# Reordering of tensor-engine and scalar-engine work around the convolution layer norm (value projections, output-projection half, early Sqrt)

A Trainium2 kernel in raw Bass, reviewed for correctness before it was run.

## The reference

~~~python
import jax, jax.numpy as jnp
from jax import lax
import numpy as np
D_MODEL = 1024
BATCH = 1
SEQ = 256
DEPTH = 1
CHUNK = 64
Q_BLOCK = 128
MEM_LEN = 256
D_MIX = D_MODEL
MLA_HEADS = 8
MLA_NOPE = 64
MLA_ROPE = 32
MLA_V = 64
MLA_WIDTH = MLA_HEADS * MLA_V
Q_LORA = 256
KV_LORA = 128
ROPE_THETA = 10000.0
CONV_CH = D_MIX - MLA_WIDTH
CONV_WIDTH = 31
IN_COLS = Q_LORA + KV_LORA + MLA_ROPE + 2 * CONV_CH
X_HEADS = 4
X_HEAD_DIM = D_MODEL // X_HEADS
N_EXPERTS = 32
TOP_K = 4
D_FF_EXPERT = D_MODEL
SWIGLU_LIMIT = 7.0
SWIGLU_ALPHA = 1.702
MOE_BLOCK = 256
NORM_EPS = 1e-5
MAX_OFFSET = 4096
kernel_name = "hybrid_mla_conformer_memxattn_moe"
def rmsnorm(x, g):
    xf = x.astype(jnp.float32)
    y = xf * lax.rsqrt(jnp.mean(xf * xf, axis=-1, keepdims=True) + NORM_EPS)
    return (y * g.astype(jnp.float32)).astype(x.dtype)
def layernorm(x, g, b):
    xf = x.astype(jnp.float32)
    mu = jnp.mean(xf, axis=-1, keepdims=True)
    var = jnp.mean(jnp.square(xf - mu), axis=-1, keepdims=True)
    y = (xf - mu) * lax.rsqrt(var + NORM_EPS)
    return (y * g.astype(jnp.float32) + b.astype(jnp.float32)).astype(x.dtype)
def rope_angles(pos):
    inv = ROPE_THETA ** (-jnp.arange(0, MLA_ROPE, 2, dtype=jnp.float32) / MLA_ROPE)
    ang = pos.astype(jnp.float32)[..., None] * inv
    return jnp.cos(ang), jnp.sin(ang)
def apply_rope(x, cos, sin):
    half = x.shape[-1] // 2
    x1 = x[..., :half].astype(jnp.float32)
    x2 = x[..., half:].astype(jnp.float32)
    return jnp.concatenate([x1 * cos - x2 * sin, x1 * sin + x2 * cos], axis=-1).astype(x.dtype)
def mla_attention(c_q, c_kv, k_rope_raw, pos, g_q, w_uq, g_kv, w_ukv):
    B, S, _ = c_q.shape
    q = (rmsnorm(c_q, g_q) @ w_uq).reshape(B, S, MLA_HEADS, MLA_NOPE + MLA_ROPE)
    q_nope, q_rope = q[..., :MLA_NOPE], q[..., MLA_NOPE:]
    kv = (rmsnorm(c_kv, g_kv) @ w_ukv).reshape(B, S, MLA_HEADS, MLA_NOPE + MLA_V)
    k_nope, v = kv[..., :MLA_NOPE], kv[..., MLA_NOPE:]
    cos, sin = rope_angles(pos)
    q_rope = apply_rope(q_rope, cos[:, :, None, :], sin[:, :, None, :])
    k_rope = apply_rope(k_rope_raw, cos, sin)
    scale = (MLA_NOPE + MLA_ROPE) ** -0.5
    chunk_id = jnp.arange(S) // CHUNK
    outs = []
    for blk in range(S // Q_BLOCK):
        q0, q1 = blk * Q_BLOCK, (blk + 1) * Q_BLOCK
        s = (jnp.einsum('bqhd,bkhd->bhqk', q_nope[:, q0:q1], k_nope[:, :q1])
             + jnp.einsum('bqhr,bkr->bhqk', q_rope[:, q0:q1], k_rope[:, :q1]))
        s = s.astype(jnp.float32) * scale
        mask = chunk_id[None, :q1] <= chunk_id[q0:q1, None]
        s = jnp.where(mask[None, None], s, -jnp.inf)
        p = jax.nn.softmax(s, axis=-1).astype(v.dtype)
        outs.append(jnp.einsum('bhqk,bkhd->bqhd', p, v[:, :q1]))
    return jnp.concatenate(outs, axis=1).reshape(B, S, MLA_WIDTH)
def conformer_conv(u, w_dw, b_dw, g_ln, b_ln):
    a, gate = u[..., :CONV_CH], u[..., CONV_CH:]
    z = a * jax.nn.sigmoid(gate)
    z = lax.conv_general_dilated(
        z, w_dw[:, None, :], window_strides=(1,), padding=[(CONV_WIDTH - 1, 0)],
        dimension_numbers=('NWC', 'WIO', 'NWC'), feature_group_count=CONV_CH) + b_dw
    return jax.nn.silu(layernorm(z, g_ln, b_ln))
def memory_cross_attention(h, mem_n, w_xq, w_xkv, w_xo):
    B, S, _ = h.shape
    M = mem_n.shape[1]
    q = (h @ w_xq).reshape(B, S, X_HEADS, X_HEAD_DIM)
    kv = (mem_n @ w_xkv).reshape(B, M, 2, X_HEADS, X_HEAD_DIM)
    k, v = kv[:, :, 0], kv[:, :, 1]
    s = jnp.einsum('bqhd,bmhd->bhqm', q, k).astype(jnp.float32) * (X_HEAD_DIM ** -0.5)
    p = jax.nn.softmax(s, axis=-1).astype(v.dtype)
    o = jnp.einsum('bhqm,bmhd->bqhd', p, v).reshape(B, S, D_MODEL)
    return o @ w_xo
def moe_ffn(h, w_router, b_router, w_up, b_up, w_down, b_down):
    B, S, D = h.shape
    N = B * S
    t = h.reshape(N, D)
    logits = (t @ w_router + b_router).astype(jnp.float32)
    top_val, top_idx = lax.top_k(logits, TOP_K)
    gates = jax.nn.softmax(top_val, axis=-1)
    A = N * TOP_K
    flat_e = top_idx.reshape(A)
    flat_tok = jnp.repeat(jnp.arange(N, dtype=jnp.int32), TOP_K)
    flat_g = gates.reshape(A)
    order = jnp.argsort(flat_e)
    se = flat_e[order]
    counts = jnp.bincount(flat_e, length=N_EXPERTS)
    start = jnp.cumsum(counts) - counts
    padded = (counts + MOE_BLOCK - 1) // MOE_BLOCK * MOE_BLOCK
    pend = jnp.cumsum(padded)
    pstart = pend - padded
    dest = pstart[se] + (jnp.arange(A) - start[se])
    P = A + N_EXPERTS * MOE_BLOCK
    nb = P // MOE_BLOCK
    slot_tok = jnp.full((P,), N, dtype=jnp.int32).at[dest].set(flat_tok[order])
    slot_gate = jnp.zeros((P,), jnp.float32).at[dest].set(flat_g[order])
    blk_e = jnp.minimum(jnp.searchsorted(pend, jnp.arange(nb) * MOE_BLOCK, side='right'),
                        N_EXPERTS - 1)
    t_pad = jnp.concatenate([t, jnp.zeros((1, D), t.dtype)], axis=0)
    def expert_block(args):
        tok, e = args
        xb = t_pad[tok]
        up = xb @ w_up[e] + b_up[e]
        glu, lin = up[:, :D_FF_EXPERT], up[:, D_FF_EXPERT:]
        glu = jnp.minimum(glu, SWIGLU_LIMIT)
        lin = jnp.clip(lin, -SWIGLU_LIMIT, SWIGLU_LIMIT)
        act = glu * jax.nn.sigmoid(SWIGLU_ALPHA * glu) * (lin + 1)
        return act @ w_down[e] + b_down[e]
    y = lax.map(expert_block, (slot_tok.reshape(nb, MOE_BLOCK), blk_e))
    y = y.reshape(P, D) * slot_gate[:, None].astype(y.dtype)
    out = jax.ops.segment_sum(y, slot_tok, num_segments=N + 1)[:N]
    return out.reshape(B, S, D)
def setup_inputs(seed: int = 0) -> dict:
    key = jax.random.key(seed)
    ks = jax.random.split(key, 32)
    f32 = jnp.float32
    L = DEPTH
    def w(k, shape, fan_in):
        return jax.random.normal(k, shape, f32) * (fan_in ** -0.5)
    def gain(k, shape):
        return 1.0 + 0.02 * jax.random.normal(k, shape, f32)
    def bias(k, shape):
        return 0.01 * jax.random.normal(k, shape, f32)
    x = jax.random.normal(ks[0], (BATCH, SEQ, D_MODEL), f32)
    mem = jax.random.normal(ks[1], (BATCH, MEM_LEN, D_MODEL), f32)
    offs = jax.random.randint(ks[2], (BATCH, 1), 0, MAX_OFFSET, dtype=jnp.int32)
    positions = offs + jnp.arange(SEQ, dtype=jnp.int32)[None, :]
    return {
        "x": x,
        "mem": mem,
        "positions": positions,
        "g_mix": gain(ks[3], (L, D_MODEL)),
        "w_in": w(ks[4], (L, D_MODEL, IN_COLS), D_MODEL),
        "g_q": gain(ks[5], (L, Q_LORA)),
        "w_uq": w(ks[6], (L, Q_LORA, MLA_HEADS * (MLA_NOPE + MLA_ROPE)), Q_LORA),
        "g_kv": gain(ks[7], (L, KV_LORA)),
        "w_ukv": w(ks[8], (L, KV_LORA, MLA_HEADS * (MLA_NOPE + MLA_V)), KV_LORA),
        "w_dw": w(ks[9], (L, CONV_WIDTH, CONV_CH), CONV_WIDTH),
        "b_dw": bias(ks[10], (L, CONV_CH)),
        "g_conv_ln": gain(ks[11], (L, CONV_CH)),
        "b_conv_ln": bias(ks[12], (L, CONV_CH)),
        "w_out": w(ks[13], (L, D_MIX, D_MODEL), D_MIX),
        "g_xattn": gain(ks[14], (L, D_MODEL)),
        "g_mem": gain(ks[15], (L, D_MODEL)),
        "w_xq": w(ks[16], (L, D_MODEL, D_MODEL), D_MODEL),
        "w_xkv": w(ks[17], (L, D_MODEL, 2 * D_MODEL), D_MODEL),
        "w_xo": w(ks[18], (L, D_MODEL, D_MODEL), D_MODEL),
        "g_ffn": gain(ks[19], (L, D_MODEL)),
        "w_router": w(ks[20], (L, D_MODEL, N_EXPERTS), D_MODEL),
        "b_router": bias(ks[21], (L, N_EXPERTS)),
        "w_up": w(ks[22], (L, N_EXPERTS, D_MODEL, 2 * D_FF_EXPERT), D_MODEL),
        "b_up": bias(ks[23], (L, N_EXPERTS, 2 * D_FF_EXPERT)),
        "w_down": w(ks[24], (L, N_EXPERTS, D_FF_EXPERT, D_MODEL), D_FF_EXPERT),
        "b_down": bias(ks[25], (L, N_EXPERTS, D_MODEL)),
        "g_final": gain(ks[26], (D_MODEL,)),
    }
def reference(x, mem, positions, g_mix, w_in, g_q, w_uq, g_kv, w_ukv, w_dw, b_dw,
              g_conv_ln, b_conv_ln, w_out, g_xattn, g_mem, w_xq, w_xkv, w_xo,
              g_ffn, w_router, b_router, w_up, b_up, w_down, b_down, g_final):
    o1 = Q_LORA
    o2 = o1 + KV_LORA
    o3 = o2 + MLA_ROPE
    for l in range(DEPTH):
        h = rmsnorm(x, g_mix[l])
        u = h @ w_in[l]
        y_mla = mla_attention(u[..., :o1], u[..., o1:o2], u[..., o2:o3], positions,
                              g_q[l], w_uq[l], g_kv[l], w_ukv[l])
        y_conv = conformer_conv(u[..., o3:], w_dw[l], b_dw[l], g_conv_ln[l], b_conv_ln[l])
        x = x + jnp.concatenate([y_mla, y_conv], axis=-1) @ w_out[l]
        x = x + memory_cross_attention(rmsnorm(x, g_xattn[l]), rmsnorm(mem, g_mem[l]),
                                       w_xq[l], w_xkv[l], w_xo[l])
        x = x + moe_ffn(rmsnorm(x, g_ffn[l]), w_router[l], b_router[l],
                        w_up[l], b_up[l], w_down[l], b_down[l])
    return rmsnorm(x, g_final)
_drawn_inputs = setup_inputs
def setup_inputs(seed=0):
    import zlib
    import numpy as np
    out = dict(_drawn_inputs(seed))
    spreads = {}
    factors = {'g_q': 4.188,
     'g_kv': 5.365,
     'b_conv_ln': 20.251,
     'g_xattn': 24.73,
     'b_up': 34.028,
     'b_down': 39.333,
     'g_final': 7.86,
     'b_dw': 8.0,
     'g_conv_ln': 7.451,
     'g_mem': 3.831,
     'g_ffn': 3.937,
     'b_router': 7.729}
    for name, (base, spread) in spreads.items():
        noise = np.random.default_rng([zlib.crc32(name.encode()), seed]).standard_normal(out[name].shape)
        drawn = base * np.exp(spread * noise) if base else spread * noise
        out[name] = __import__('jax').numpy.asarray(drawn.astype(out[name].dtype))
    for name, factor in factors.items():
        out[name] = (out[name] * factor).astype(out[name].dtype)
    return out
~~~

## The kernel before

This version passed the check below.

Parts that the change does not touch are left out, as marked.

~~~python
import numpy as np
import concourse.bass as bass
from concourse import mybir
from contextlib import ExitStack
D = 1024
T = 256
M = 256
P = 128
KT = D // P
TT = T // P
CHUNK = 64
HEADS, NOPE, ROPE, VDIM = 8, 64, 32, 64
QK = NOPE + ROPE
Q_LORA, KV_LORA = 256, 128
CONV, TAPS = 512, 31
CT = CONV // P
CONV_V = 3
TOK_COLS = Q_LORA + KV_LORA + ROPE
IN_COLS = TOK_COLS + 2 * CONV
XH, XD = 4, 256
E, TOPK, FF = 32, 4, 1024
CAP = 64
LIMIT, ALPHA = 7.0, 1.702
EPS = 1e-5
ROPE_THETA = 10000.0
MASKED = -1e30
TURN = E // 4 + 1
ABSENT = 4096.0
SLAB = 2 * D
NVEC = 15 + 4 * KT
BANK = 512
def trunk_jobs():
    jobs = [("vec", "v", "v")]
    jobs += [(f"hT{i}", "v", "v") for i in range(4)]
    jobs += [(f"u{t}", "v", "v") for t in range(2)]
    jobs += [(f"cv{c}", "a", "v") for c in range(4)]
    jobs += [(f"mT{i}", "a", "a") for i in range(4)]
    jobs += [(f"xk{i}", "a", "a") for i in range(2)]
    jobs += [("cqT", "v", "v"), ("ckvT", "v", "v"), ("krT", "a", "a")]
    jobs += [(f"q{t}{h}", "a", "a") for t in range(2) for h in range(2)]
    jobs += [(f"kn{i}", "a", "a") for i in range(4)]
    jobs += [(f"v{t}", "a", "a") for t in range(2)]
    jobs += [(f"qT{i}", "a", "a") for i in range(4)]
    jobs += [(f"s0{i}", "v", "v") for i in range(2)]
    jobs += [(f"s1{i}", "v", "v") for i in range(4)]
    jobs += [(f"xk{i}", "a", "a") for i in range(2, 4)]
    jobs += [(f"pT0{i}", "a", "a") for i in range(2)]
    jobs += [(f"pT1{i}", "a", "a") for i in range(4)]
    jobs += [(f"o{t}", "v", "v") for t in range(2)]
    jobs += [("xv0", "a", "a")]
    jobs += [(f"oT{t}", "v", "v") for t in range(2)]
    jobs += [("mean", "v", "v"), ("xv1", "a", "a"), ("var", "a", "v"), ("xv2", "a", "a")]
    jobs += [(f"w{t}{n}", "v", "v") for t in range(2) for n in range(2)]
    jobs += [("h2T00", "v", "v"), ("h2T01", "v", "v"), ("h2T10", "v", "v"), ("h2T11", "v", "v")]
    jobs += [(f"xq{i}", "a", "a") for i in range(4)]
    jobs += [(f"xs{t}{g}", "v", "v") for t in range(2) for g in range(2)]
    jobs += [("xv3", "a", "a")]
    jobs += [(f"xp{t}{g}", "a", "a") for t in range(2) for g in range(2)]
    jobs += [(f"xo{i}", "a", "a") for i in range(4)]
    jobs += [(f"wo{t}{n}", "v", "v") for t in range(2) for n in range(2)]
    jobs += [(f"tT{t}{i}", "v", "v") for t in range(2) for i in range(2)]
    jobs += [("lg0", "v", "v"), ("lg1", "v", "v")]
    jobs += [("count", "v", "v"), ("rank", "v", "v"), ("meta", "v", "v"), ("gT", "a", "a")]
    return jobs
def build_program(nc, x, mem, positions, g_mix, w_in, g_q, w_uq, g_kv, w_ukv, w_dw, b_dw, g_conv_ln,
                  b_conv_ln, w_out, g_xattn, g_mem, w_xq, w_xkv, w_xo, g_ffn, w_router, b_router,
                  w_up, b_up, w_down, b_down, g_final, out):
    fp32, i32, u32 = mybir.dt.float32, mybir.dt.int32, mybir.dt.uint32
    ALU = mybir.AluOpType
    ACT = mybir.ActivationFunctionType
    AX = mybir.AxisListType
    ctx = ExitStack()
    with ctx:
        def sb(name, cols, dt=fp32):
            return ctx.enter_context(nc.sbuf_tensor(name, [P, cols], dt))
        def sem(name):
            return ctx.enter_context(nc.semaphore(name))
        ring = sb("ring", 20 * SLAB)
        def slab(i, n=1):
            return ring[:, i * SLAB:(i + n) * SLAB]
        def carve(base, sizes):
            found = {}
            for name, n in sizes:
                found[name] = (base, n)
                base += n
            return found, base
        w_in_sb = ring[:, 0:KT * IN_COLS].rearrange("p (k n) -> p k n", k=KT)
        low, end = carve(KT * IN_COLS, [
            ("uq", 2 * HEADS * QK), ("ukv", HEADS * (NOPE + VDIM)), ("cqT", 2 * T), ("ckvT", T),
            ("krow", TT * QK), ("mask", TT * T), ("vrow1", P), ("vrow2", P), ("sg", 2 * T), ("trig", 2 * TT * 16)])
        assert end <= 8 * SLAB
        high, end = carve(8 * SLAB, [
            ("u", TT * TOK_COLS), ("qtok", TT * HEADS * QK), ("KT", HEADS * T), ("qT", HEADS * T),
            ("V", TT * HEADS * VDIM), ("S0", HEADS * P), ("S1", HEADS * T), ("PT0", HEADS * P),
            ("PT1", HEADS * T), ("z", CT * (TAPS - 1 + T)), ("acc", CT * T),
            ("freq", 16), ("pos", 2 * TT)])
        assert end <= 16 * SLAB
        def part(name):
            base, n = low[name] if name in low else high[name]
            return ring[:, base:base + n]
        uq_sb = part("uq").rearrange("p (k n) -> p k n", k=2)
        ukv_sb = part("ukv").rearrange("p (h n) -> p h n", h=HEADS)
        cqT = part("cqT").rearrange("p (k t) -> p k t", k=2)
        ckvT = part("ckvT")
        krow = part("krow").rearrange("p (a n) -> p a n", a=TT)
        mask = part("mask").rearrange("p (a k) -> p a k", a=TT)
        vrow1, vrow2 = part("vrow1"), part("vrow2")
        sg = part("sg").rearrange("p (a t) -> p a t", a=2)
        trig = part("trig").rearrange("p (f a j) -> p f a j", f=2, a=TT)
        u_tok = part("u").rearrange("p (a n) -> p a n", a=TT)
        q_tok = part("qtok").rearrange("p (a h n) -> p a h n", a=TT, h=HEADS)
        KTs = part("KT").rearrange("p (h t) -> p h t", h=HEADS)
        qTs = part("qT").rearrange("p (h t) -> p h t", h=HEADS)
        Vs = part("V").rearrange("p (a n) -> p a n", a=TT)
        S0 = part("S0").rearrange("p (h k) -> p h k", h=HEADS)
        S1 = part("S1").rearrange("p (h k) -> p h k", h=HEADS)
        PT0 = part("PT0").rearrange("p (h q) -> p h q", h=HEADS)
        PT1 = part("PT1").rearrange("p (h a q) -> p h a q", h=HEADS, a=TT)
        z = part("z").rearrange("p (c t) -> p c t", c=CT)
        acc = part("acc").rearrange("p (c t) -> p c t", c=CT)
        o_tok = part("S0").rearrange("p (a n) -> p a n", a=TT)
        rtmp = part("S1")[:, 0:4 * HEADS * 16].rearrange("p (i h j) -> p i h j", i=4, h=HEADS)
# ... lines 123 to 129 left out
        wk_sb = slab(16, 4).rearrange("p (k n) -> p k n", k=KT)
        wout_sb = slab(16, 4).rearrange("p (k n) -> p k n", k=KT)
        wv_sb = slab(0, 4).rearrange("p (k n) -> p k n", k=KT)
        wxq_sb = slab(4, 4).rearrange("p (k n) -> p k n", k=KT)
# ... lines 134 to 140 left out
        hT = buf_f[:, :].rearrange("p (k t) -> p k t", k=KT)
        yT = hT
        conv_prod = buf_f[:, D:2 * D].rearrange("p (i t) -> p i t", i=4)
        h2T = hT
# ... lines 145 to 170 left out
        newton = sb("newton", 2)
        scrap = sb("scrap", 4)
        eps = sb("eps", 1)
        freq = part("freq")
        pos_i = part("pos")[:, 0:TT].bitcast(i32)
# ... lines 176 to 198 left out
        COMBINE = (6, 7, 4, 5)
        rt = buf_m
        banks = [ctx.enter_context(nc.psum_tensor(f"bank{i}", [P, BANK], fp32)) for i in range(8)]
        full = {"v": sem("psum_full_for_vector"), "a": sem("psum_full_for_scalar")}
        drained = {"v": sem("psum_drained_by_vector"), "a": sem("psum_drained_by_scalar")}
        JOBS = trunk_jobs()
# ... lines 205 to 209 left out
        NDRAIN = {s: sum(1 for j in JOBS if j[2] == s) for s in "va"}
# ... lines 211 to 230 left out
        ROOTS = ["x", "mem", "cq", "ckv", "var", "x1", "x2", "out0", "out1"]
# ... lines 232 to 296 left out
        def _(sp):
# ... lines 298 to 322 left out
            wait_drained(sp, "xk3")
            sp.dma_start(wout_sb, w_out[0].rearrange(kp, p=P)).then_inc(loaded["wout"], 16)
            wait_drained(sp, "s13")
            w_xq_v = w_xq[0].rearrange(kp, p=P)
# ... lines 327 to 350 left out
            for h in range(2):
                sp.dma_start(y_sb[h * 64:h * 64 + E, :], b_down[0, :, h * BANK:(h + 1) * BANK]).then_inc(loaded["bdown"], 16)
            load_down(0)
            sp.wait_ge(rows_ready, TT)
# ... lines 355 to 389 left out
        def _(pool):
            g = nc.gpsimd
            steps = [0]
            def done(ins):
                steps[0] += 1
                ins.then_inc(const_ready, 1)
                pool.wait_ge(const_ready, steps[0])
            done(g.memset(eps[:, :], EPS))
            done(g.memset(ident[:, :], 0.0))
            done(g.affine_select(out=ident[:, :], in_=ident[:, :], compare_op=ALU.not_equal, fill=1.0,
# ... lines 400 to 469 left out
        N_CONST = 9 + 17 + 1 + 3 + 2
        @block.scalar
        def _(act):
# ... lines 473 to 478 left out
            def root(dst, src, n):
                a.activation(dst, src, ACT.Sqrt, bias=eps[:, 0:1], scale=1.0 / n).then_inc(root_ready, 1)
            def drain(job, ins):
                ins.then_inc(drained["a"], 1)
            act.wait_ge(const_ready, 1)
            a.activation(scrap[:, 0:1], eps[:, 0:1], ACT.Sqrt)
            for i in range(TT):
                act.wait_ge(loaded[f"x{i}"], 16)
# ... lines 487 to 510 left out
                a.activation(sg[:, c % 2, :], bank_of(job)[:, T:2 * T], ACT.Sigmoid).then_inc(gate_sig, 1)
            gate_job(0)
            gate_job(1)
            wait_drained(act, "vec")
            for i in range(4):
                job = f"mT{i}"
                wait_full(act, job)
                b = bank_of(job)
                link(a.activation(mT[:, 2 * i, :], b[:, 0:T], ACT.Copy, scale=gm_sb[:, 2 * i:2 * i + 1]))
                drain(job, a.activation(mT[:, 2 * i + 1, :], b[:, T:2 * T], ACT.Copy,
                                        scale=gm_sb[:, 2 * i + 1:2 * i + 2]))
            gate_job(2)
            gate_job(3)
            act.wait_ge(cq_squares, 4)
            root(roots[:, 4:6], stat[:, 4:6], Q_LORA)
            root(roots[:, 6:8], stat[:, 6:8], KV_LORA)
            def key_job(i):
                job = f"xk{i}"
                wait_full(act, job)
                drain(job, a.activation(kTm[:, 2 * i:2 * i + 2, :].rearrange("p k m -> p (k m)"),
                                        bank_of(job)[:, :], ACT.Copy))
            def value_job(i):
                job = f"xv{i}"
                n, t = divmod(i, 2)
                wait_full(act, job)
                drain(job, a.activation(vm[:, n, t * BANK:(t + 1) * BANK], bank_of(job)[:, :], ACT.Copy))
            key_job(0)
            key_job(1)
            wait_full(act, "krT")
            drain("krT", a.activation(KTs[NOPE:QK, :, :],
                                      bank_of("krT")[NOPE:QK, 0:T].unsqueeze(1).broadcast_to([ROPE, HEADS, T]), ACT.Copy))
            for t in range(TT):
                for h in range(2):
                    job = f"q{t}{h}"
                    wait_full(act, job)
                    drain(job, a.activation(q_tok[:, t, 4 * h:4 * h + 4, :].rearrange("p h n -> p (h n)"),
                                            bank_of(job)[:, 0:4 * QK], ACT.Copy))
            for i in range(4):
                job = f"kn{i}"
                wait_full(act, job)
                drain(job, a.activation(KTs[0:NOPE, 2 * i:2 * i + 2, :].rearrange("p h t -> p (h t)"),
                                        bank_of(job)[0:NOPE, :], ACT.Copy))
            for t in range(TT):
                job = f"v{t}"
                wait_full(act, job)
                drain(job, a.activation(Vs[:, t, :], bank_of(job)[:, :], ACT.Copy))
            for i in range(4):
                job = f"qT{i}"
                wait_full(act, job)
                drain(job, a.activation(qTs[0:QK, 2 * i:2 * i + 2, :].rearrange("p h t -> p (h t)"),
                                        bank_of(job)[0:QK, :], ACT.Copy))
            act.wait_ge(s_ready, 1)
            a.activation(part("S0"), part("S0"), ACT.Exp, scale=float(QK) ** -0.5).then_inc(e_ready, 1)
            act.wait_ge(s_ready, 2)
            a.activation(part("S1"), part("S1"), ACT.Exp, scale=float(QK) ** -0.5).then_inc(e_ready, 1)
            key_job(2)
            key_job(3)
            for i in range(2):
                job = f"pT0{i}"
                wait_full(act, job)
                drain(job, a.activation(PT0[:, 4 * i:4 * i + 4, :].rearrange("p h q -> p (h q)"),
                                        bank_of(job)[:, :], ACT.Copy))
            for i in range(4):
                job = f"pT1{i}"
                wait_full(act, job)
                drain(job, a.activation(PT1[:, 2 * i:2 * i + 2].rearrange("p h a q -> p (h a q)"),
                                        bank_of(job)[:, :], ACT.Copy))
            value_job(0)
            wait_drained(act, "mean")
            a.activation(sq4, acc, ACT.Square).then_inc(zsq_ready, 1)
            value_job(1)
            wait_full(act, "var")
            root(rstd_t, bank_of("var")[:, 0:T], 1)
            act.wait_ge(ln_ready, CT)
            a.activation(sq4, acc, ACT.Sigmoid).then_inc(lnsig_ready, 1)
            value_job(2)
            for t in range(TT):
                wait_drained(act, f"w{t}1")
                a.activation(slab(13)[:, t * D:(t + 1) * D], xs[:, t, :], ACT.Square,
                             accum_out=stat[:, 8 + t:9 + t]).then_inc(x1_squares, 1)
            act.wait_ge(x1_squares, TT)
            root(roots[:, 8:10], stat[:, 8:10], D)
            for i in range(4):
                job = f"xq{i}"
                wait_full(act, job)
                drain(job, a.activation(qT2[:, 2 * i:2 * i + 2, :].rearrange("p k t -> p (k t)"),
                                        bank_of(job)[:, :], ACT.Copy))
            act.wait_ge(x1_scale, 1)
            for t in range(TT):
                wait_drained(act, f"xs{t}1")
                v = px[:, t].rearrange("p h m -> p (h m)")
                a.activation(v, v, ACT.Exp, scale=stat[:, 8 + t:9 + t]).then_inc(xe_ready, 1)
            value_job(3)
            for t in range(TT):
                for g in range(2):
                    job = f"xp{t}{g}"
                    wait_full(act, job)
                    drain(job, a.activation(ptx[:, 2 * g:2 * g + 2, :, t * P:(t + 1) * P],
                                            bank_of(job)[:, :].rearrange("p (h a q) -> p h a q", h=2, a=2), ACT.Copy))
            for i in range(4):
                job = f"xo{i}"
                wait_full(act, job)
                drain(job, a.activation(oT2[:, 2 * i:2 * i + 2, :].rearrange("p k t -> p (k t)"),
                                        bank_of(job)[:, :], ACT.Copy))
            a.activation(scrap[:, 1:2], eps[:, 0:1], ACT.Sqrt)
            for t in range(TT):
                wait_drained(act, f"wo{t}1")
                a.activation(rows[:, t].rearrange("p k q -> p (k q)"), xs[:, t, :], ACT.Square,
                             accum_out=stat[:, 10 + t:11 + t]).then_inc(x2_squares, 1)
            act.wait_ge(x2_squares, TT)
            root(roots[:, 10:12], stat[:, 10:12], D)
            a.activation(scrap[:, 2:3], eps[:, 0:1], ACT.Exp)
            act.wait_ge(x2_scale, 1)
            for t in range(TT):
                a.activation(rows[:, t].rearrange("p k q -> p (k q)"), xs[:, t, :], ACT.Copy,
                             scale=stat[:, 10 + t:11 + t]).then_inc(rows_normed, 1)
            act.wait_ge(top_ready, 1)
            a.activation(stat[:, 16:16 + TT * TOPK], stat[:, 16:16 + TT * TOPK], ACT.Exp).then_inc(topexp_ready, 1)
            wait_full(act, "gT")
            a.activation(PT2[:, 0:P], bank_of("gT")[:, 0:P], ACT.Copy).then_inc(pt_copied, 1)
            drain("gT", a.activation(PT2[:, P:T], bank_of("gT")[:, P:T], ACT.Copy))
            a.activation(scrap[:, 0:1], eps[:, 0:1], ACT.Copy).then_inc(y_ready, 1)
            wait_drained(act, "meta")
            def gathered(b):
                act.wait_ge(g_full, b + 1)
                a.activation(G_sb, banks[4][:, :], ACT.Copy).then_inc(g_copied, 1)
            def gathered_columns(b):
                act.wait_ge(x_full, b + 1)
                a.activation(xg.rearrange("p (h c) s -> p c h s", h=2),
                             banks[2][:, :].rearrange("p (c h s) -> p c h s", c=4, h=2), ACT.Copy).then_inc(xg_ready, 1)
            gathered(0)
            gathered_columns(0)
            with act.Fori(0, E) as e:
                extra = act.value_load(meta_i[0:1, bass.ds(e, 1)], min_val=0, max_val=T // CAP - 1)
                first = act.value_load(meta_i[0:1, bass.ds(e + E, 1)], min_val=0, max_val=E + T * TOPK // CAP)
                with act.Fori(0, act.snap(extra + 1)) as r:
                    b = act.snap(first + r)
                    a.activation(scrap[:, 3:4], eps[:, 0:1], ACT.Sigmoid)
                    act.wait_ge(up_steps, b * KT + KT)
                    a.activation(U_sb[:, :, 0:64].rearrange("p j q -> p q j"),
                                 banks[0][:, :].rearrange("p (q j) -> p q j", j=KT), ACT.Copy).then_inc(u_by_a, 1)
                    for i in range(2):
                        act.wait_ge(glu_ready, b * 2 + (i + 1))
                        a.activation(sig[:, 4 * i:4 * i + 4, :], A_sb[:, 4 * i:4 * i + 4, 0, :], ACT.Sigmoid,
                                     scale=ALPHA).then_inc(sig_ready, 1)
                    act.wait_ge(pt_full, b + 2)
# ... lines 657 to 664 left out
            last_r = act.value_load(meta_i[0:1, E - 1:E], min_val=0, max_val=T // CAP - 1)
            a.activation(scrap[:, 1:2], eps[:, 0:1], ACT.Sqrt)
            for t in range(TT):
                act.wait_ge(y_added, act.snap((last_b + last_r) * 4 + (7 + 2 * t)))
# ... lines 669 to 673 left out
        def _(dve):
# ... lines 675 to 718 left out
            ROUND = 12582912.0
# ... lines 720 to 814 left out
            for t in range(TT):
                wait_full(dve, f"oT{t}")
                free(f"oT{t}", v.tensor_copy(yT[:, 0:4, t * P:(t + 1) * P],
                                             bank_of(f"oT{t}")[:, :].rearrange("p (k q) -> p k q", k=4)))
            conv_taps(range(24, TAPS))
            dve.wait_ge(conv_step, conv_n[0])
            wait_full(dve, "mean")
            free("mean", v.tensor_tensor(acc, acc, bank_of("mean")[:, 0:T].unsqueeze(1).broadcast_to([P, CT, T]), ALU.subtract))
            wait_drained(dve, "mean")
            wait_root(dve, "var")
            link(v.reciprocal(rstd_t, rstd_t))
            q = part("PT0")[:, 0:T]
            link(v.tensor_tensor(q, rstd_t, rstd_t, ALU.mult))
            free("var", v.scalar_tensor_tensor(q, bank_of("var")[:, 0:T], EPS, q, ALU.add, ALU.mult))
            wait_drained(dve, "var")
            link(v.tensor_scalar(q, q, -0.5, 1.5, ALU.mult, ALU.add))
            link(v.tensor_tensor(rstd_t, rstd_t, q, ALU.mult))
# ... lines 832 to 835 left out
            dve.wait_ge(lnsig_ready, 1)
            v.tensor_tensor(yT[:, 4:8, :], acc, sq4, ALU.mult).then_inc(yconv_ready, 1)
            def channels(jobs, t, dst, gain):
                for i in range(2):
# ... lines 840 to 844 left out
            for t in range(TT):
                for n in range(2):
                    job = f"w{t}{n}"
                    wait_full(dve, job)
                    s = xs[:, t, n * BANK:(n + 1) * BANK]
                    free(job, v.tensor_tensor(s, bank_of(job)[:, :], s, ALU.add))
            channels("h2T", 0, h2T, gx_sb)
# ... lines 852 to 868 left out
            for t in range(TT):
                for n in range(2):
                    job = f"wo{t}{n}"
                    wait_full(dve, job)
                    s = xs[:, t, n * BANK:(n + 1) * BANK]
                    free(job, v.tensor_tensor(s, bank_of(job)[:, :], s, ALU.add))
            channels("tT", 0, tT, gf_sb)
# ... lines 876 to 939 left out
            v.tensor_copy(gates2[:, :, 64:64 + E], gate).then_inc(gates_ready, 1)
            v.tensor_copy(newton[:, 0:1], eps[:, 0:1]).then_inc(y_added, 1)
            wait_drained(dve, "meta")
            dve.wait_ge(loaded["bup"], 32)
            def add_up(b):
                for t in range(TT):
                    for n in range(2):
                        dve.wait_ge(c_full, b * 4 + (2 * t + n + 1))
                        s = xs[:, t, n * BANK:(n + 1) * BANK]
                        v.tensor_tensor(s, banks[COMBINE[2 * t + n]][:, :], s, ALU.add).then_inc(y_added, 1)
            def onehot(b):
# ... lines 951 to 990 left out
        def _(pe):
# ... lines 992 to 1034 left out
            def key_job(i):
# ... lines 1036 to 1042 left out
                end(f"xk{i}", ins)
            def value_job(i):
                b = begin(f"xv{i}")
                a, n = divmod(i, 2)
                pe.wait_ge(loaded["wv"], 16)
                for k in range(KT):
                    ins = t_.matmul(b[:, :], mT[:, k, a * P:(a + 1) * P], wv_sb[:, k, n * BANK:(n + 1) * BANK],
                                    start=k == 0, stop=k == KT - 1)
                end(f"xv{i}", ins)
# ... lines 1052 to 1074 left out
                    for k in range(2):
                        ins = t_.matmul(b[:, 0:4 * QK], cqT[:, k, t * P:(t + 1) * P],
                                        uq_sb[:, k, h * 4 * QK:(h + 1) * 4 * QK], start=k == 0, stop=k == 1)
                    end(f"q{t}{h}", ins)
            wait_drained(pe, "ckvT")
            pe.wait_ge(loaded["ukv"], 16)
            for i in range(4):
                b = begin(f"kn{i}")
                for h in range(2):
                    ins = t_.matmul(b[0:NOPE, h * T:(h + 1) * T], ukv_sb[:, 2 * i + h, 0:NOPE], ckvT, start=True, stop=True)
                end(f"kn{i}", ins)
            for t in range(TT):
                b = begin(f"v{t}")
                end(f"v{t}", t_.matmul(b[:, :], ckvT[:, t * P:(t + 1) * P], ukv_sb[:, :, NOPE:], start=True, stop=True))
            pe.wait_ge(q_ready, TT)
            for i in range(4):
                b = begin(f"qT{i}")
                for h in range(2):
                    for a in range(TT):
                        ins = t_.transpose(b[0:QK, h * T + a * P:h * T + (a + 1) * P], q_tok[:, a, 2 * i + h, :], ident[:, :])
                end(f"qT{i}", ins)
            wait_drained(pe, "qT3")
            wait_drained(pe, "kn3")
            for i in range(2):
                b = begin(f"s0{i}")
                for h in range(4):
                    ins = t_.matmul(b[:, h * P:(h + 1) * P], qTs[0:QK, 4 * i + h, 0:P], KTs[0:QK, 4 * i + h, 0:P],
                                    start=True, stop=True)
                end(f"s0{i}", ins)
            for i in range(4):
                b = begin(f"s1{i}")
                for h in range(2):
                    ins = t_.matmul(b[:, h * T:(h + 1) * T], qTs[0:QK, 2 * i + h, P:T], KTs[0:QK, 2 * i + h, :],
                                    start=True, stop=True)
                end(f"s1{i}", ins)
            key_job(2)
            key_job(3)
            pe.wait_ge(e_ready, 1)
            for i in range(2):
                b = begin(f"pT0{i}")
                for h in range(4):
                    ins = t_.transpose(b[:, h * P:(h + 1) * P], S0[:, 4 * i + h, :], ident[:, :])
                end(f"pT0{i}", ins)
            pe.wait_ge(e_ready, 2)
            for i in range(4):
                b = begin(f"pT1{i}")
                for h in range(2):
                    for a in range(2):
                        ins = t_.transpose(b[:, (2 * h + a) * P:(2 * h + a + 1) * P],
                                           S1[:, 2 * i + h, a * P:(a + 1) * P], ident[:, :])
                end(f"pT1{i}", ins)
            wait_drained(pe, "pT13")
            for t in range(TT):
                b = begin(f"o{t}")
                for h in range(HEADS):
                    for a in range(t + 1):
                        lhs = PT0[:, h, :] if t == 0 else PT1[:, h, a, :]
                        ins = t_.matmul(b[:, h * VDIM:(h + 1) * VDIM], lhs, Vs[:, a, h * VDIM:(h + 1) * VDIM],
                                        start=a == 0, stop=a == t)
                end(f"o{t}", ins)
            value_job(0)
            wait_drained(pe, "o1")
            for t in range(TT):
                b = begin(f"oT{t}")
                for k in range(4):
                    ins = t_.transpose(b[:, k * P:(k + 1) * P], o_tok[:, t, k * P:(k + 1) * P], ident[:, :])
                end(f"oT{t}", ins)
            pe.wait_ge(loaded["wout"], 16)
            wait_drained(pe, "oT1")
            wb = {(t, n): begin(f"w{t}{n}") for t in range(TT) for n in range(2)}
            for t in range(TT):
                for n in range(2):
                    for k in range(4):
                        t_.matmul(wb[t, n][:, :], yT[:, k, t * P:(t + 1) * P], wout_sb[:, k, n * BANK:(n + 1) * BANK],
                                  start=k == 0, stop=False)
            b = begin("mean")
            pe.wait_ge(const_ready, N_CONST)
            pe.wait_ge(conv_step, TAPS * CONV_V)
            pe.wait_ge(conv_pool_step, TAPS * (CT - CONV_V))
            for c in range(CT):
                ins = t_.matmul(b[:, 0:T], mean_w[:, :], acc[:, c, :], start=c == 0, stop=c == CT - 1)
            end("mean", ins)
            value_job(1)
            b = begin("var")
            pe.wait_ge(zsq_ready, 1)
            for c in range(CT):
                ins = t_.matmul(b[:, 0:T], mean_w[:, :], sq4[:, c, :], start=c == 0, stop=c == CT - 1)
            end("var", ins)
            value_job(2)
            pe.wait_ge(yconv_ready, 1)
            for t in range(TT):
                for n in range(2):
                    for k in range(4, KT):
                        ins = t_.matmul(wb[t, n][:, :], yT[:, k, t * P:(t + 1) * P], wout_sb[:, k, n * BANK:(n + 1) * BANK],
                                        start=False, stop=k == KT - 1)
                    end(f"w{t}{n}", ins)
            def residual_transposes(jobs, t):
                for i in range(2):
                    b = begin(f"{jobs}{t}{i}")
                    for k in range(4):
                        at = (4 * i + k) * P
                        ins = t_.transpose(b[:, k * P:(k + 1) * P], xs[:, t, at:at + P], ident[:, :])
                    end(f"{jobs}{t}{i}", ins)
            wait_drained(pe, "w01")
            residual_transposes("h2T", 0)
            wait_drained(pe, "w11")
            residual_transposes("h2T", 1)
            for i in range(4):
                b = begin(f"xq{i}")
                for j in range(2):
                    for k in range(KT):
                        wait_drained(pe, f"h2T1{k // 4}")
                        pe.wait_ge(loaded[f"wxq{k // 4}"], 16)
                        at = (2 * i + j) * P
                        ins = t_.matmul(b[:, j * T:(j + 1) * T], wxq_sb[:, k, at:at + P], h2T[:, k, :],
                                        start=k == 0, stop=k == KT - 1)
                end(f"xq{i}", ins)
            for t in range(TT):
                for g in range(2):
                    b = begin(f"xs{t}{g}")
                    for h in range(2):
                        wait_drained(pe, f"xq{2 * g + h}")
                        for k in range(2):
                            c = 2 * (2 * g + h) + k
                            ins = t_.matmul(b[:, h * M:(h + 1) * M], qT2[:, c, t * P:(t + 1) * P], kTm[:, c, :],
                                            start=k == 0, stop=k == 1)
                    end(f"xs{t}{g}", ins)
            value_job(3)
            for t in range(TT):
                pe.wait_ge(px_ready, t + 1)
                for g in range(2):
                    b = begin(f"xp{t}{g}")
                    for h in range(2):
                        for a in range(2):
                            ins = t_.transpose(b[:, (2 * h + a) * P:(2 * h + a + 1) * P],
                                               px[:, t, 2 * g + h, a * P:(a + 1) * P], ident[:, :])
                    end(f"xp{t}{g}", ins)
            wait_drained(pe, "xp11")
            wait_drained(pe, "xv3")
            for i in range(4):
                b = begin(f"xo{i}")
                for j in range(2):
                    for a in range(2):
                        c = 2 * i + j
                        ins = t_.matmul(b[:, j * T:(j + 1) * T], vm[:, a, c * P:(c + 1) * P], ptx[:, c // 2, a, :],
                                        start=a == 0, stop=a == 1)
                end(f"xo{i}", ins)
            pe.wait_ge(loaded["wxo"], 16)
            for t in range(TT):
                for n in range(2):
                    b = begin(f"wo{t}{n}")
                    for k in range(KT):
                        wait_drained(pe, f"xo{k // 2}")
                        ins = t_.matmul(b[:, :], oT2[:, k, t * P:(t + 1) * P], wxo_sb[:, k, n * BANK:(n + 1) * BANK],
                                        start=k == 0, stop=k == KT - 1)
                    end(f"wo{t}{n}", ins)
            wait_drained(pe, "wo01")
            residual_transposes("tT", 0)
            wait_drained(pe, "wo11")
# ... lines 1234 to 1243 left out
            b = begin("count")
            t_.matmul(b[0:E, 0:1], pick[:, 0, :], ones[:, 0:1], start=True, stop=False)
            end("count", t_.matmul(b[0:E, 0:1], pick[:, 1, :], ones[:, 0:1], start=False, stop=True))
            b = begin("rank")
            t_.matmul(b[:, 0:E], before[:, :], pick[:, 0, :], start=True, stop=True)
            t_.matmul(b[:, E:2 * E], ones[:, :], pick[:, 0, :], start=True, stop=False)
            end("rank", t_.matmul(b[:, E:2 * E], before[:, :], pick[:, 1, :], start=False, stop=True))
            b = begin("meta")
            wait_drained(pe, "count")
# ... lines 1253 to 1280 left out
            with pe.Fori(0, E // 2) as pair:
                for odd in range(2):
# ... lines 1283 to 1286 left out
                    with pe.Fori(0, pe.snap(extra + 1)) as r:
                        n = pe.snap(first + r)
                        pe.wait_ge(xg_ready, n + 1)
                        for k in range(KT):
                            pe.wait_ge(slab_in[up0 + k], pair * 16 + 16)
                            w = slab(up0 + k)
                            for c in range(2):
                                for h in range(2):
                                    ins = t_.matmul(banks[c][h * 64:(h + 1) * 64, :], xg[:, k, :],
                                                    w[:, h * FF + c * BANK:h * FF + (c + 1) * BANK],
                                                    start=k == 0, stop=k == KT - 1)
                            ins.then_inc(up_steps, 1)
# ... lines 1299 to 1316 left out
                        for j in range(KT):
# ... lines 1318 to 1325 left out
                            for h in range(2):
                                ins = t_.matmul(banks[5][h * 64:(h + 1) * 64, :], actT[:, j, :], w[:, h * BANK:(h + 1) * BANK],
                                                start=j == 0, stop=j == KT - 1)
                            if j % 2 == 1:
# ... lines 1330 to 1336 left out
_INS = ['x', 'mem', 'positions', 'g_mix', 'w_in', 'g_q', 'w_uq', 'g_kv', 'w_ukv', 'w_dw', 'b_dw', 'g_conv_ln',
        'b_conv_ln', 'w_out', 'g_xattn', 'g_mem', 'w_xq', 'w_xkv', 'w_xo', 'g_ffn', 'w_router', 'b_router',
        'w_up', 'b_up', 'w_down', 'b_down', 'g_final']
def kernel(**inputs):
    import concourse.bacc as bacc
    from concourse.bass_utils import run_bass_kernel_spmd
    nc = bacc.Bacc("TRN2", target_bir_lowering=False, num_devices=1)
    arrays, args = {}, []
    for name in _INS:
        a = np.ascontiguousarray(inputs[name])
        arrays[f"in_{name}_dram"] = a
        args.append(nc.dram_tensor(f"in_{name}_dram", a.shape, mybir.dt.from_np(a.dtype), kind="ExternalInput").ap())
    args.append(nc.dram_tensor("out_dram", (1, T, D), mybir.dt.float32, kind="ExternalOutput").ap())
# ... lines 1350 to 1353 left out
~~~

## The change

The layer norm of the convolution branch is a chain across engines: mean on the tensor engine, subtract on the vector engine, square and root on the scalar engine. The change takes the second memory-value projection `xv1` off that chain by issuing it after `var` on both the tensor and scalar engines. One attention half of the output projection, `attention_half(1, 1)`, now fills the tensor engine's wait between `mean` and `var`. A dummy Sqrt ahead of `wait_full(act, "var")` is meant to bring in the Sqrt table while the variance is still being computed.

~~~diff
--- before.py
+++ after.py
@@ -48,9 +48,9 @@
     jobs += [(f"pT1{i}", "a", "a") for i in range(4)]
     jobs += [(f"o{t}", "v", "v") for t in range(2)]
     jobs += [("xv0", "a", "a")]
     jobs += [(f"oT{t}", "v", "v") for t in range(2)]
-    jobs += [("mean", "v", "v"), ("xv1", "a", "a"), ("var", "a", "v"), ("xv2", "a", "a")]
+    jobs += [("mean", "v", "v"), ("var", "a", "v"), ("xv1", "a", "a"), ("xv2", "a", "a")]
     jobs += [(f"w{t}{n}", "v", "v") for t in range(2) for n in range(2)]
     jobs += [("h2T00", "v", "v"), ("h2T01", "v", "v"), ("h2T10", "v", "v"), ("h2T11", "v", "v")]
     jobs += [(f"xq{i}", "a", "a") for i in range(4)]
     jobs += [(f"xs{t}{g}", "v", "v") for t in range(2) for g in range(2)]
@@ -577,13 +577,14 @@
                                         bank_of(job)[:, :], ACT.Copy))
             value_job(0)
             wait_drained(act, "mean")
             a.activation(sq4, acc, ACT.Square).then_inc(zsq_ready, 1)
-            value_job(1)
+            a.activation(scrap[:, 3:4], eps[:, 0:1], ACT.Sqrt)
             wait_full(act, "var")
             root(rstd_t, bank_of("var")[:, 0:T], 1)
             act.wait_ge(ln_ready, CT)
             a.activation(sq4, acc, ACT.Sigmoid).then_inc(lnsig_ready, 1)
+            value_job(1)
             value_job(2)
             for t in range(TT):
                 wait_drained(act, f"w{t}1")
                 a.activation(slab(13)[:, t * D:(t + 1) * D], xs[:, t, :], ACT.Square,
@@ -1141,26 +1142,29 @@
                 end(f"oT{t}", ins)
             pe.wait_ge(loaded["wout"], 16)
             wait_drained(pe, "oT1")
             wb = {(t, n): begin(f"w{t}{n}") for t in range(TT) for n in range(2)}
-            for t in range(TT):
-                for n in range(2):
-                    for k in range(4):
-                        t_.matmul(wb[t, n][:, :], yT[:, k, t * P:(t + 1) * P], wout_sb[:, k, n * BANK:(n + 1) * BANK],
-                                  start=k == 0, stop=False)
+            def attention_half(t, n):
+                for k in range(4):
+                    t_.matmul(wb[t, n][:, :], yT[:, k, t * P:(t + 1) * P], wout_sb[:, k, n * BANK:(n + 1) * BANK],
+                              start=k == 0, stop=False)
+            attention_half(0, 0)
+            attention_half(0, 1)
+            attention_half(1, 0)
             b = begin("mean")
             pe.wait_ge(const_ready, N_CONST)
             pe.wait_ge(conv_step, TAPS * CONV_V)
             pe.wait_ge(conv_pool_step, TAPS * (CT - CONV_V))
             for c in range(CT):
                 ins = t_.matmul(b[:, 0:T], mean_w[:, :], acc[:, c, :], start=c == 0, stop=c == CT - 1)
             end("mean", ins)
-            value_job(1)
+            attention_half(1, 1)
             b = begin("var")
             pe.wait_ge(zsq_ready, 1)
             for c in range(CT):
                 ins = t_.matmul(b[:, 0:T], mean_w[:, :], sq4[:, c, :], start=c == 0, stop=c == CT - 1)
             end("var", ins)
+            value_job(1)
             value_job(2)
             pe.wait_ge(yconv_ready, 1)
             for t in range(TT):
                 for n in range(2):
~~~

## The check

The check is the build for the chip, then a run in the instruction-level simulator with its race detector on. The run must end, and the outputs must be finite and agree with the reference within bounds. The ways it can end:

A. it passes
B. a data race: two accesses to the same memory (SBUF, PSUM or DRAM) that nothing orders, a PSUM bank conflict among them
C. a semaphore race: a wait that different increments can meet, or an increment or clear that is not ordered with a wait and can change what the wait sees
D. deadlock or hang: instructions wait on each other for ever, whether the build finds the cycle, the simulator stops, or the run times out
E. NaN or inf turns up in an output or on the way
F. wrong values: finite, but they differ from the reference by more than the check allows
G. a read of memory that was never written or still holds another tile's data, or an access out of bounds
H. the build refuses the kernel: no space, an operand or instruction that the hardware rules do not allow, or a check of the builder such as low-precision accumulation
I. the chip stops the program with an error

## The review, before the run

**Job order against semaphore counts.** This is the riskiest part, because bank and wait thresholds appear to come from positions in `JOBS`.
- On the full-for-scalar stream the list now reads `xv0`, `var`, `xv1`, `xv2`.
- The tensor engine calls `end("xv0")`, `end("mean")` (vector stream), `end("var")`, then `value_job(1)` and `value_job(2)`. The order matches.
- The scalar engine consumes `value_job(0)`, `wait_full(act, "var")`, `value_job(1)`, `value_job(2)`. The order matches.
- On the drained-by-scalar stream, `xv0`, `xv1`, `xv2` keep their order. On the drained-by-vector stream, `mean`, `var`, `w00` do. Totals are unchanged, so later thresholds stay put.

**PSUM banks.** The table lines are not shown, so this assumes index modulo 8.
- `mean` is job 53, bank 5. `var` moves from 55 to 54 (bank 7 to 6). `xv1` moves from 54 to 55 (bank 6 to 7). `xv2` is 56, bank 0. `w00`..`w11` are 57 to 60, banks 1 to 4.
- Those eight jobs occupy eight distinct banks, so no open `w` group shares a bank with `mean`, `var` or the value jobs. The start matmul of `attention_half(1, 1)` clears written-bits only in bank 4.
- Banks 6 and 7 were last used by `pT12` and `pT13`. `wait_drained(pe, "pT13")` closed both long before.
- Next users: `h2T01` (62) takes bank 6 after `var` drains, and `h2T10` (63) takes bank 7 after `xv1` drains.
- Both scalar and vector read `var`. The vector read and `free("var", ...)` follow `wait_root(dve, "var")`, so the scalar read is ordered before reuse.

**Deadlock.**
- `var` needs `zsq_ready`. That needs the scalar Square, which needs `mean` drained by vector. None of these needs `attention_half(1, 1)` or `xv1`.
- The scalar root needs only `var`. The Sigmoid needs `ln_ready` from vector, which needs the root. `value_job(1)` on scalar comes after the Sigmoid and waits for a matmul that the tensor engine issues without waiting for vector.
- The tensor engine then blocks on `yconv_ready`, which comes from vector after `lnsig_ready`. Scalar has signalled that before it reaches `xv1`.
- `h2T10` and `h2T11` wait for the `xv1` and `xv2` drains, which scalar performs before `wait_drained(act, "w01")`. There is no cycle.

**SBUF reuse.**
- `attention_half(1, 1)` reads `yT[:, 0:4, P:T]`, written by the `oT1` drain and guarded by `wait_drained(pe, "oT1")`. `conv_prod` is `buf_f[:, D:2 * D]`, the upper half, so it does not overlap the first four channel blocks.
- `h2T` aliases `yT`, but vector writes it only after draining all four `w` jobs. Those need every matmul on `yT` finished.
- `xv1` still writes `vm[:, 0, 512:1024]`. The `xo` jobs wait for `xv3`, a later drain on the same scalar stream.
- `sq4` is rewritten by the Sigmoid only after `ln_ready`, hence after the `var` matmuls that read it.

**The new Sqrt.** It reads `eps`, ready since `act.wait_ge(const_ready, 1)`, and writes `scrap[:, 3:4]`. The visible code never reads that column, and only scalar writes it again, inside the expert loop. Columns 0 and 1 were already written twice by scalar in the version that passed. The new instruction increments nothing, so `root_ready` counts do not move.

**Accumulation and numerics.** Each `w` group still runs k = 0..3 with start on k = 0, then k = 4..7 with stop at the end. `attention_half` uses `wb[t, n]` and does not touch the outer `b` or `ins`. Each output receives the same products in the same order, so values should be identical. No shape or dtype changes.

**Least trusted place:** the omitted bank and count tables, and the omitted sync-queue loads. If one of those loads relied on `var` being drained to imply `xv1` was drained, that implication is gone. The visible `wait_drained(sp, ...)` calls are on `xk3` and `s13`, both earlier, and nothing seen uses such an inference.

Chances: A 94%, B 2%, C 1%, D 1.5%, E 0.3%, F 0.5%, G 0.3%, H 0.3%, I 0.1%.

Forecast: A.

## The result

The version passed the check.

## Which parts matter

Each of these was run through the same check:

- the change without its part at lines 52 to 52 (from `jobs += [("mean", "v", "v"), ("xv1", "a", "a"), ("var", "a", "v"), ("x`) of the kernel before: passed the check
- the change without its part at lines 581 to 581 (from `value_job(1)`) of the kernel before: failed with a data race ("PsumBankConflict: PSUM bank conflict (core 0): PE WRITE(bank7) and the earlier Activation READ(bank7) both use PSUM bank 7, partitions 0-31, and nothing orders them: the earlier instruction is Activation instruction #59 and engine PE is only synchronized with Activation instructions through #58. Two engines may not access one 2048-byte PSUM bank within the same 32-partition quadrant at the same time, reads included and whether or not their bytes overlap (here partitions 0-127 on Activation and 0-127 on PE): the bank is one single-ported RAM per partition")

## Why

**The count of `xv1` calls.** Each call of `value_job(1)` on the scalar engine copies one PSUM bank and increments `drained["a"]` once. The change deletes the old call, putting the dummy Sqrt in its place, and adds one after the Sigmoid. There is still exactly one.

The run without the part at line 581 shows what the slip costs. The old call came back while the new one stayed, so scalar drained `xv1` twice. The check failed with "PE WRITE(bank7) and the earlier Activation READ(bank7)", the tensor engine being synchronized only "through #58".

Counting `trunk_jobs()` from 0 gives `var` 54, `xv1` 55, `h2T10` 63. With banks taken modulo 8, `xv1` and `h2T10` share bank 7, and `var` has bank 6. The message's bank number fits this.

The numbers also fit one reading. The first `xv1` copy already meets the drain count on which `h2T10` should wait. The other path from scalar to the tensor engine is the Sigmoid, `lnsig_ready`, vector, then `pe.wait_ge(yconv_ready, 1)`. The second copy is the very next scalar activation after that Sigmoid. So #58 would be the Sigmoid and #59 the second copy, which nothing orders before the transposes into bank 7. The lines that would confirm #58 and #59 by count are omitted, so that mapping is inferred. The dummy Sqrt was missing from that run too, but it reads `eps` and writes `scrap`, so it has no part in a PSUM conflict.

**The job list.** The list, the tensor engine and the scalar engine now all say `var`, `xv1`, `xv2`. The run with the old list also passed, so this edit is not needed for correctness here. With the old list `xv1` counts before `var`, while the tensor engine ends `var` first. `wait_full(act, "var")` then needs both increments, so it holds until `xv1` has also finished. `wait_full` for `xv1` needs one fewer, and scalar has already passed the larger wait. Nothing is read early, and `xv1` on the tensor engine needs nothing from scalar beyond that point. By this counting the list edit frees `var` from waiting for `xv1`.

The opposite mismatch would be dangerous. Suppose the list said `var`, `xv1` while the tensor engine still ended `xv1` first. The increment of `xv1` could then satisfy `wait_full(act, "var")`, and the root could read the bank of `var` before its matmuls finished (not run).

**The moved half of the projection.** `attention_half(1, 1)` opens its group in the bank of `w11`, index 60, bank 4. `mean` has bank 5, `var` 6, `xv1` 7, `xv2` 0. No other group opens in bank 4 before `k in range(4, KT)` resumes with `start=False`. The Trainium skill's PSUM page says a first matmul clears written-bits only in the bank it writes, so those partial sums survive. A `mean` or `var` written into the bank of an open `w` group would destroy them, unless the omitted waits in `begin` stopped it first (not run). The operands are ready because of `pe.wait_ge(loaded["wout"], 16)` and `wait_drained(pe, "oT1")`.

**`sq4` used twice.** The Sigmoid overwrites `sq4`, which the `var` matmuls read. On scalar, `wait_full(act, "var")` comes earlier in program order and `act.wait_ge(ln_ready, CT)` stands between. Neither was moved.

**No cycle.** `var` waits on `zsq_ready`, whose Square follows `value_job(0)` and waits for `mean` to drain. Scalar signals `lnsig_ready` before it waits for `xv1`. The tensor engine issues `xv1` and `xv2` before `pe.wait_ge(yconv_ready, 1)`, so among these waits no engine waits on one that is held behind it.

**Not settled.** The bodies of `begin`, `end` and the waits are omitted. No run isolates the moved tensor-engine lines or the dummy Sqrt, and no timing is shown.

## On a chip

The pass says nothing about speed: whether the early Sqrt really hides a table switch, which the Trainium skill's "ScalarE: Activation LUTs" page puts at about 2.7 µs, and whether the new order shortens the layer norm, would have to be measured. This rests on that page for the cost and on nothing shown for the gain.

## The review in hindsight

The forecast was right. The deciding step was the count on the scalar stream: "On the drained-by-scalar stream, `xv0`, `xv1`, `xv2` keep their order", with "Totals are unchanged, so later thresholds stay put." The run in which `xv1` was drained twice failed at exactly that point.

The assumed modulo-8 bank table is borne out as far as the failing run reaches, since its message names bank 7, the bank the review gave to `xv1` and `h2T10`. The statement that `h2T10` waits for the `xv1` drain named the pair of accesses that, by the reading above, conflicted there.

On the full-for-scalar stream the job-order section stopped at "The order matches" and did not ask what a mismatch would do. Counting the old list would have shown that direction to be merely later, not unsafe, which agrees with the passing run. That leaves the risk ranking coarse, but no conclusion was shown to be wrong.

## What to carry to other kernels

When a job is moved in a pipeline whose waits are counts, check that each engine still runs its produce and drain steps exactly once. A duplicated drain left a PSUM read that the next writer of the bank did not wait for, and the result was a bank conflict. Then compare the order in the count table with the order on the producing engine, and work out for each mismatch whether a wait becomes later or can be met by the wrong increment. Here a stale table passed because the consumer's first wait covered both jobs.
